# A change to a kernel

A Trainium2 kernel in raw Bass. Each change is traced through the code before it is run; then its result is given, and at the end why.

## The inputs

From the reference program:

~~~python
D_MODEL = 1024
BATCH = 1
SEQ = 256
DEPTH = 2
DEC_BATCH = 8
DEC_SEQ = 4
PAST_LEN = 2048
PAGE_SIZE = 128
D_MIX = 2 * D_MODEL
D_POOL = D_MIX // 4
POOL_WINDOWS = (2, 4, 8, 16)
POOL_GROUPS = len(POOL_WINDOWS)
POOL_GROUP = D_POOL // POOL_GROUPS
POOL_BUF = max(POOL_WINDOWS) - 1
D_SSM = D_MIX - D_POOL
HEAD_DIM = 64
N_HEADS = D_SSM // HEAD_DIM
N_GROUPS = 4
HEADS_PER_GROUP = N_HEADS // N_GROUPS
D_STATE = 128
CONV_W = 4
CHUNK = 128
D_XBC = D_SSM + 2 * N_GROUPS * D_STATE
D_IN_PROJ = D_POOL + D_SSM + D_XBC + N_HEADS
D_FF = 2816
N_EXPERTS = 8
TOP_K = 2
D_FF_EXPERT = 2816
N_DENSE = (DEPTH + 1) // 2
N_MOE = DEPTH // 2
ALPHA = (2.0 * DEPTH) ** 0.25
BETA = (8.0 * DEPTH) ** -0.25
LN_EPS = 1e-5
RMS_EPS = 1e-6
kernel_name = "pool_ssd_hybrid_decode_step"
~~~

The reference program's inputs, by name, type and shape:

~~~text
x_prompt: float32 [1, 256, 1024]
x_sample: float32 [8, 4, 1024]
state_pool: float32 [2, 8, 15, 512]
state_conv: float32 [2, 8, 3, 2560]
state_ssm: float32 [2, 8, 24, 64, 128]
w_in: float32 [2, 1024, 4632]
conv_w: float32 [2, 4, 2560]
conv_b: float32 [2, 2560]
dt_bias: float32 [2, 24]
A_log: float32 [2, 24]
D_skip: float32 [2, 24]
ssm_norm_w: float32 [2, 1536]
pool_w: float32 [2, 4, 128, 128]
pool_scale: float32 [2, 512]
w_out: float32 [2, 2048, 1024]
ln1_g: float32 [2, 1024]
ln1_b: float32 [2, 1024]
ln2_g: float32 [2, 1024]
ln2_b: float32 [2, 1024]
ffn_w_gate: float32 [1, 1024, 2816]
ffn_w_up: float32 [1, 1024, 2816]
ffn_w_down: float32 [1, 2816, 1024]
router_w: float32 [1, 1024, 8]
router_b: float32 [1, 8]
moe_w_gate: float32 [1, 8, 1024, 2816]
moe_w_up: float32 [1, 8, 1024, 2816]
moe_w_down: float32 [1, 8, 2816, 1024]
~~~

## The kernel

This version passes the check below. Parts that the changes do not touch are left out, as marked.

~~~python
from contextlib import ExitStack
import numpy as np
import concourse.bass as bass
from concourse import mybir
F32 = mybir.dt.float32
F32R = mybir.dt.float32r
I32 = mybir.dt.int32
ALU = mybir.AluOpType
ACT = mybir.ActivationFunctionType
AX = mybir.AxisListType
P = 128
D = 1024
SEQ = 256
NB, DL = 8, 4
NS = NB * DL
T = SEQ + NS
KD = D // P
D_POOL, D_SSM, N_STATE, N_GRP, NH, HD = 512, 1536, 128, 4, 24, 64
D_XBC = D_SSM + 2 * N_GRP * N_STATE
D_IN = D_POOL + D_SSM + D_XBC + NH
CW = 4
HIST = CW - 1
PB = 15
WINDOWS = (2, 4, 8, 16)
D_FF = 2816
NE = 8
DEPTH = 2
ALPHA = (2.0 * DEPTH) ** 0.25
LN_EPS, RMS_EPS = 1e-5, 1e-6
XT = D_XBC // P
ST = D_SSM // P
GT = ST // N_GRP
MT = (D_POOL + D_SSM) // P
FT = D_FF // P
HG = NH // N_GRP
# ... lines 36 to 40 left out
PLINE = PB + SEQ + NB * PSEG
# ... lines 42 to 78 left out
assert U_EXP % RING == 0
C_ID, C_TRI, C_TRI2, C_ONES, C_BLK2, C_STRI, C_IOTA = (i * P for i in range(7))
C_REV = 7 * P
C_INVC = C_REV + NE
# ... lines 83 to 85 left out
def shape_constants():
# ... lines 87 to 96 left out
    c[:, C_REV:C_REV + NE] = NE - np.arange(NE)[None, :]
# ... lines 98 to 103 left out
R_CW, R_CB, R_NW, R_PS, R_A = 0, CW * XT, CW * XT + XT, CW * XT + XT + ST, CW * XT + XT + ST + N_GRP
R_L1G, R_L1B, R_L2G, R_L2B, R_B = 0, KD, 2 * KD, 3 * KD, 4 * KD
class Unit:
    def __init__(self, k, it=0, per=0):
        assert per % RING == 0
        self.slot = k % RING
        self.n = k + per * it if per else k
        self.round = k // RING + (per // RING) * it if per else k // RING
    @property
    def multiplied(self):
        return self.n + RING + 1
class Count:
    def __init__(self, sem):
        self.sem, self.n, self.it, self.per = sem, 0, 0, 0
# ... lines 118 to 121 left out
class _Loop:
# ... lines 123 to 129 left out
    def __exit__(self, *error):
        c = self.c
        if error[0] is None:
            assert c.n - self.start == self.new[1], (c.n - self.start, self.new[1])
# ... lines 134 to 137 left out
        self.engine, self.own, self.last = engine, Count(sem), None
# ... lines 139 to 142 left out
        self.last = c
# ... lines 144 to 146 left out
def trunk(nc, x_prompt, x_sample, state_pool, state_conv, state_ssm, w_in, conv_w, conv_b, dt_bias, A_log, D_skip,
          ssm_norm_w, pool_w, pool_scale, w_out, ln1_g, ln1_b, ln2_g, ln2_b, ffn_w_gate, ffn_w_up, ffn_w_down,
          router_w, router_b, moe_w_gate, moe_w_up, moe_w_down, consts,
          y_prompt, y_sample, pool_p, conv_p, ssm_p, pool_s, conv_s, ssm_s):
    with ExitStack() as ctx:
        base = -(-nc.sbuf_base // 64) * 64
        end = nc.sbuf_usable_end
        def at(name, shape, offset, dt=F32):
            size = 4 * int(np.prod(shape[1:]))
            assert offset % 32 == 0, name
            assert base + offset + size <= end, (name, base + offset + size, end)
            return nc.alloc_sbuf_tensor_at(name, shape, dt, offset=base + offset)
        sems = {}
        def sem(name):
            if name not in sems:
                sems[name] = ctx.enter_context(nc.semaphore(name))
            return sems[name]
# ... lines 164 to 178 left out
        y = m2.take("y", [P, ST, T])
        utail = m2.take("utail", [P, N_GRP, (NB + 1) * PB])
        assert m2.o <= m.o
        cst = m.take("cst", [P, C_N])
        par_a = [m.take(f"par_a{l}", [P, R_A]) for l in range(DEPTH)]
        par_b = [m.take(f"par_b{l}", [P, R_B]) for l in range(DEPTH)]
        bias_h = [m.take(f"bias_h{l}", [P, NH]) for l in range(DEPTH)]
        alog = [m.take(f"alog{l}", [P, NH]) for l in range(DEPTH)]
        dsk = [m.take(f"dsk{l}", [P, ST]) for l in range(DEPTH)]
        dskb = [m.take(f"dskb{l}", [P, NH]) for l in range(DEPTH)]
        wdt = [m.take(f"wdt{l}", [P, KD, NH]) for l in range(DEPTH)]
        plw = m.take("plw", [P, N_GRP, P])
        rw = m.take("rw", [P, KD, NE])
        rb = m.take("rb", [P, NE])
        dts = {n: m.take("dt_" + n, [P, 3, NH]) for n in
               ("v", "a", "e", "s", "s2", "p", "dt", "dtA", "cum", "tot", "ew", "etot")}
        expA = m.take("expA", [P, NH])
# ... lines 196 to 198 left out
        selc = m.take("selc", [P, NH], F32R)
# ... lines 200 to 204 left out
        zs = m.take("zs", [P, ST, T])
        o_conv = m.o - arena
        conv = m.take("conv", [P, XT, CLINE])
        o_pad = m.o - arena
        xpad = m.take("xpad", [P, XT, CLINE])
# ... lines 210 to 212 left out
        histc = ar(o_h).take("histc", [NB * HIST, D_XBC])
        win_a = m.take("win_a", [P, N_GRP, PLINE])
        win_b = m.take("win_b", [P, N_GRP, PLINE])
        histp = ar(m.o - arena).take("histp", [NB * PB, D_POOL])
        pdiff = m.take("pdiff", [P, N_GRP, T])
        ctail = m.take("ctail", [P, XT, (NB + 1) * HIST])
        xact = ar(o_pad).take("xact", [P, XT, T])
        m = ar(o_conv)
        ecp = m.take("ecp", [P, ST, P + NS])
# ... lines 222 to 228 left out
        assert m4.o <= m.o
        xdt = m.take("xdt", [P, D_SSM])
        assert m3.o <= m.o
# ... lines 232 to 235 left out
        assert m3.o - arena <= o_pad
        assert m.o - arena <= o_pad
        m = ar(o_pad + 4 * XT * T)
# ... lines 239 to 241 left out
        hout = ar(o_dec).take("hout", [P, ST, P])
# ... lines 243 to 247 left out
        sq = ar(0).take("sq", [P, ST, T])
# ... lines 249 to 260 left out
        assert m.o - arena <= o_h
        m = ar(0)
        xin = m.take("xin", [P, 3, D])
        prow = [m.take(f"prow{l}", [P, 2, P]) for l in range(DEPTH)]
# ... lines 265 to 281 left out
        rt = {n: m.take("rt_" + n, [P, 3, NE]) for n in ("lg", "c1", "oh1", "lg2", "c2", "oh2", "G", "M", "t")}
        posm = m.take("posm", [P, 3, NE + 1])
# ... lines 284 to 286 left out
        bank = [ctx.enter_context(nc.psum_tensor(f"bank{i}", [P, 512], F32)) for i in range(8)]
# ... lines 288 to 313 left out
            last.then_inc(split_done, 1)
        def three(out, wh, wl, mh, ml, start, stop):
            nc.tensor.matmul(out, wh, mh, start=start, stop=False, skip_group_check=True)
            nc.tensor.matmul(out, wh, ml, start=False, stop=False, skip_group_check=True)
            return nc.tensor.matmul(out, wl, mh, start=False, stop=stop, skip_group_check=True)
        def three_t(out, xh_, xl_, wh, wl, start, stop):
            nc.tensor.matmul(out, xh_, wh, start=start, stop=False, skip_group_check=True)
            nc.tensor.matmul(out, xl_, wh, start=False, stop=False, skip_group_check=True)
            return nc.tensor.matmul(out, xh_, wl, start=False, stop=stop, skip_group_check=True)
        def zero(out, n, m_=P):
            nc.tensor.matmul(out, zer[:, 0:m_], zer[:, 0:1].to_broadcast([P, n]), start=True, stop=False, skip_group_check=True)
        def add(out, a, b, stop=False):
            return nc.tensor.matmul(out, a, b, start=False, stop=stop, skip_group_check=True)
        def view(t, w):
            return t[:, :].rearrange("p (k c) -> p k c", c=w)
        wv = [w_in[l].rearrange("(k p) c -> p k c", p=P) for l in range(DEPTH)]
        gv = ffn_w_gate[0].rearrange("(k p) c -> p k c", p=P)
        uv = ffn_w_up[0].rearrange("(k p) c -> p k c", p=P)
        ov = [w_out[l].rearrange("(k p) c -> p k c", p=P) for l in range(DEPTH)]
        dv = ffn_w_down[0].rearrange("(k p) c -> p k c", p=P)
        egv = moe_w_gate[0].rearrange("e (k p) c -> e p k c", p=P)
        euv = moe_w_up[0].rearrange("e (k p) c -> e p k c", p=P)
        edv = moe_w_down[0].rearrange("e (k p) c -> e p k c", p=P)
        XCOL = D_POOL + D_SSM
        NL = DEPTH * 12 + 3
        block = ctx.enter_context(nc.Block())
        @block.sync
        def _(sp):
            q = sem("x_loaded")
# ... lines 343 to 356 stand in the diff
                with sp.Fori(0, 2) as i:
                    for j in range(3):
                        load(Unit(b + 12 + j, i, 3), 256, wv[l][:, :, bass.ds(D_POOL + 256 * j + 768 * i, 256)])
                b += U_WIN
                for j in range(U_WOUT):
                    if j == RING:
                        sp.wait_ge(sem("tail_stored"), 64 * (l + 1))
                        for t in range(ST):
                            if t >= 3:
                                sp.wait_ge(sem(f"state_out{t % 3}"), 16 * (4 * l + t // 3))
                            sp.dma_start(h0[t % 3][:, :, :],
                                         state_ssm[l].rearrange("b h p n -> (h p) b n")[P * t:P * t + P])\
                                .then_inc(sem(f"state_in{t % 3}"), 16)
                    load(Unit(b + j), D, ov[l][:, 2 * j:2 * j + 2, :])
                b += U_WOUT
                if l == 0:
                    with sp.Fori(0, 3) as i:
                        for j in range(6):
                            load(Unit(b + j, i, 6), 256,
                                 (gv, uv)[j % 2][:, :, bass.ds(768 * i + 256 * (j // 2), 256)])
                    for j in range(18, U_GU):
                        load(Unit(b + j), 256, (gv, uv)[j % 2][:, :, 256 * (j // 2):256 * (j // 2) + 256])
                    b += U_GU
                    with sp.Fori(0, 3) as i:
                        for j in range(3):
                            load(Unit(b + j, i, 3), D, dv[:, bass.ds(2 * j + 6 * i, 2), :])
                    for j in range(9, U_DN):
                        load(Unit(b + j), D, dv[:, 2 * j:2 * j + 2, :])
            def expert(j, u, e):
# ... lines 386 to 389 left out
                else:
                    e = bass.ds(e, 1)
                if kind == "d":
                    src = (edv[e, :, f0 // P:f0 // P + 4, 512 * h:512 * h + 512] if h < 2 else
                           edv[e, :, f0 // P:f0 // P + 2, :])
                    load(u, 512 if h < 2 else D, src.rearrange("e p k c -> p (e k) c"))
                else:
                    v = egv if kind == "g" else euv
                    src = v[e, :, 4 * h:4 * h + 4, f0:f0 + w] if h < 2 else v[e, :, :, f0:f0 + w]
                    load(u, w, src.rearrange("e p k c -> p (e k) c"))
            with sp.Fori(0, NE) as e:
                for j in range(U_EXP):
                    expert(j, Unit(U_MOE + j, e, U_EXP), e)
            for j in range(AHEAD):
                expert(j, Unit(U_MOE + NE * U_EXP + j), 0)
            sp.wait_ge(sem("count_ready"), 1)
            over = sp.value_load(cnti[0:1, 0:1], min_val=0, max_val=T)
            with sp.If(over > P):
                for r in range(2):
                    b = U_MOE + NE * U_EXP * (1 + r)
                    with sp.Fori(0, NE - 1) as e:
                        for j in range(AHEAD, U_EXP + AHEAD):
                            expert(j % U_EXP, Unit(b + j, e, U_EXP), e + j // U_EXP)
                    for j in range(AHEAD, U_EXP + AHEAD):
                        expert(j % U_EXP, Unit(b + (NE - 1) * U_EXP + j), (NE - 1 + j // U_EXP) % NE)
            for a in range(3):
                sp.wait_ge(sem("out_ready"), a + 1)
                if a < 2:
                    sp.dma_start(y_prompt[0, P * a:P * a + P, :], acc[:, a, :]).then_inc(sem("y_stored"), 16)
                else:
                    sp.dma_start(y_sample.rearrange("b t d -> (b t) d"), acc[0:NS, 2, :])\
                      .then_inc(sem("y_stored"), 16)
            sp.wait_ge(sem("y_stored"), 48)
        def tile_out(l, n):
            return TILE_BANKS + 2 * U_WIN * l + n
        @block.gpsimd
        def _(pool):
            ev = Order(pool, sem("pool_did"))
            mem = Count(sem("padded"))
# ... lines 429 to 435 left out
            for l in range(DEPTH):
# ... lines 437 to 442 left out
                pool.dma_start(histc[:, :], state_conv[l].rearrange("b k c -> (b k) c")).then_inc(sem("hist_in"), 16)
                pool.dma_start(histp[:, :], state_pool[l].rearrange("b k c -> (b k) c")).then_inc(sem("hist_in"), 16)
                if l:
                    pool.wait_ge(sem("plo_done"), N_GRP)
                    pool.dma_start(plw[:, :, :], pool_w[l].rearrange("g c d -> c g d")).then_inc(sem("plw_in"), 16)
# ... lines 448 to 453 left out
                pool.wait_ge(sem("tile_out"), tile_out(l, XT))
# ... lines 455 to 461 left out
                pool.wait_ge(sem("tile_out"), tile_out(l, XT + N_GRP))
# ... lines 463 to 474 left out
                for b in range(3):
# ... lines 476 to 478 left out
                    for g in range(N_GRP):
                        k = 4 * q + g
                        if g == 2:
# ... lines 482 to 488 left out
                            ev.did(nc.gpsimd.tensor_tensor(
                                wx[0:n, :].rearrange("p (h d) -> p h d", d=HD), xdt[0:n, :].rearrange("p (h d) -> p h d", d=HD),
                                dts["ew"][0:n, b, :].unsqueeze(2).to_broadcast([n, NH, HD]), ALU.mult), wxm)
                        pool.wait_ge(sem("decay_exp"), k + 1)
                        ev.did(nc.gpsimd.tensor_tensor(
                            dec[g % 2][0:n, :, 0:n], dec[g % 2][0:n, :, 0:n],
                            cbT[0:n, g:g + 1, 0:n].to_broadcast([n, HG, n]), ALU.mult), decm)
# ... lines 496 to 498 left out
                def blocked(g):
                    if g:
                        pool.wait_ge(sem("update_mm"), ST * l + GT * g)
# ... lines 502 to 505 left out
                    ev.did(nc.gpsimd.tensor_tensor(
                        bblk[0:NS, :, :], btok[0:NS, g:g + 1, :].to_broadcast([NS, NB, P]),
                        cst[0:NS, C_BM:C_BM + NB].unsqueeze(2).to_broadcast([NS, NB, P]), ALU.mult), blkm)
                def alone(g):
                    if g:
                        pool.wait_ge(sem("yoff_mm"), ST * l + GT * g)
                    elif l:
                        pool.wait_ge(sem("yoff_mm"), ST * l)
                    ev.did(nc.gpsimd.tensor_copy(calone[:, :].rearrange("p (b x) -> p b x", b=NB)[:, :, 0:DL],
                                                 by_sample(xact[:, ST + N_GRP + g, SEQ:T])), alm)
                def summed(g):
                    pool.wait_ge(sem("sq_done"), 5 * l + g + 1)
                    for t in (1, 2):
                        if t == 2:
                            ev.sync()
                        ev.did(nc.gpsimd.tensor_tensor(sq[:, GT * g, 0:SEQ], sq[:, GT * g, 0:SEQ],
                                                       sq[:, GT * g + t, 0:SEQ], ALU.add), sqm if t == 2 else None)
                for g in range(N_GRP):
                    blocked(g)
                    alone(g)
                    if g:
                        summed(g - 1)
                summed(N_GRP - 1)
                for j in range(3):
                    pool.wait_ge(sem(f"state_out{j}"), 16 * (ST // 3) * (l + 1))
                pool.wait_ge(sem("hout_stored"), 16 * (l + 1))
            pool.wait_ge(sem("x_ready"), 32)
            pool.dma_start(gbc[:, :], ln2_g[1:2, :].to_broadcast([P, D])).then_inc(sem("ln_bc"), 16)
            pool.dma_start(bbc[:, :], ln2_b[1:2, :].to_broadcast([P, D])).then_inc(sem("ln_bc"), 16)
        @block.scalar
        def _(act):
            A = nc.scalar
            ev = Order(act, sem("act_did"))
            C = {}
            def did(ins, name=None):
                if name is None:
                    return ev.did(ins)
                if name not in C:
                    C[name] = Count(sem(name))
                return ev.did(ins, C[name])
            for name, n in (("tile_out", TILE_BANKS),):
# ... lines 547 to 574 stand in the diff
                act.wait_ge(sem("xt_turned"), k + 1)
                did(A.copy(xT[:, k, :], bank[k][:, 0:T]))
                did(A.copy(xh[:, k, :], bank[k][:, 0:T]), "x_done")
            for j in range(AHEAD):
                split_hi(act, Unit(j))
            act.wait_ge(sem("in_loaded"), 16 * NL)
            for l in range(DEPTH):
                act.wait_ge(sem("par_turned"), l + 1)
                did(A.copy(par_a[l][:, :], bank[6 + l][:, 0:R_A]))
                did(A.copy(par_b[l][:, :], bank[6 + l][:, R_A:R_A + R_B]), "params_done")
                for h in range(2):
                    w = slice(HD * h, HD * h + HD)
                    did(A.copy(dsk[l][w, :], dskb[l][w, h:NH:2]))
            did(A.activation(expA[:, :], alog[0][:, :], ACT.Exp), "params_ready")
            for l in range(DEPTH):
                b = L_BASE[l]
                act.wait_ge(sem("padded"), 1 + 2 * (l + 1))
                act.wait_ge(sem("hist_turned"), 2 * l + 1)
                did(A.copy(xpad[:, :, CS0:CS0 + NB * CSEG].rearrange("p c (b k) -> p c b k", k=CSEG)[:, :, :, 0:HIST],
                           bank[6][:, 0:XT * NB * HIST].rearrange("p (c b k) -> p c b k", b=NB, k=HIST)), "hist_done")
                act.wait_ge(sem("hist_turned"), 2 * l + 2)
                did(A.copy(upad[:, :, PS0:PS0 + NB * PSEG].rearrange("p g (b k) -> p g b k", k=PSEG)[:, :, :, 0:PB],
                           bank[7][:, 0:N_GRP * NB * PB].rearrange("p (g b k) -> p g b k", b=NB, k=PB)), "hist_done")
                def conv_in(u, j, c):
                    act.wait_ge(used, u.multiplied)
                    for h in range(2):
                        o = bank[2 * j + h]
                        cc = bass.ds(c + h, 1)
                        did(A.copy(xpad[:, cc, HIST:HIST + SEQ], o[:, 0:SEQ]))
                        did(A.copy(xpad[:, cc, CS0:CS0 + NB * CSEG].rearrange(
                            "p a (b k) -> p (a b) k", k=CSEG)[:, :, HIST:CSEG], by_sample(o[:, SEQ:T])))
                        ev.sync()
                        did(A.activation(conv[:, cc, 0:COUT], xpad[:, cc, 0:COUT], ACT.Identity,
                                         scale=par_a[l][:, bass.ds(c + h + R_CW, 1)],
                                         bias=par_a[l][:, bass.ds(c + h + R_CB, 1)]), "tile_out")
                with act.Fori(0, 3) as i:
                    with C["tile_out"].loop(i, 6, 3), ev.own.loop(i, 12, 3):
# ... lines 612 to 616 left out
                for j in range(2):
                    split_hi(act, Unit(b + 10 + j + AHEAD))
                    act.wait_ge(used, Unit(b + 10 + j).multiplied)
                    for h in range(2):
# ... lines 621 to 623 left out
                        did(A.copy(upad[:, g, PS0:PS0 + NB * PSEG].rearrange("p (b k) -> p b k", k=PSEG)[:, :, PB:],
                                   by_sample(o[:, SEQ:T])), "tile_out")
                def packed(c):
                    act.wait_ge(sem("conv_done"), XT * l + c + 1)
# ... lines 628 to 630 left out
                def pooled(g):
                    act.wait_ge(sem("pool_mm"), N_GRP * l + g + 1)
                    did(A.activation(plo[:, g, :], bank[6 + g % 2][:, 0:T], ACT.Copy,
                                     scale=par_a[l][:, R_PS + g:R_PS + g + 1]), "plo_done")
                act.wait_ge(sem("tails_packed"), 18 * l + 9)
                for j in range(6):
                    split_hi(act, Unit(b + 12 + j + AHEAD))
                    if j == 0:
                        act.wait_ge(sem("dt_a"), l + 1)
                        did(A.activation(dts["e"][:, :, :], dts["a"][:, :, :], ACT.Exp, scale=-1.0), "dt_e")
                        if l:
                            did(A.activation(expA[:, :], alog[l][:, :], ACT.Exp), "dt_e")
                    for c in range(4 * j, min(4 * j + 4, XT)):
                        packed(c)
                    act.wait_ge(used, Unit(b + 12 + j).multiplied)
                    for h in range(2):
                        did(A.activation(zs[:, 2 * j + h, :], bank[2 * (j % 3) + h][:, 0:T], ACT.Silu), "tile_out")
                    if j == 2:
                        act.wait_ge(sem("cum_mm"), l + 1)
                        did(A.copy(cumT[0:NH, :], bank[6][0:NH, 0:T]))
                        did(A.copy(cumTh[0:NH, :], bank[6][0:NH, 0:T]), "cumh")
# ... lines 652 to 692 left out
                def by_token(g):
                    act.wait_ge(sem("yoff_mm"), ST * l + GT * g + GT)
# ... lines 695 to 697 left out
                def store(t):
                    act.wait_ge(sem("state_new"), ST * l + t + 1)
# ... lines 700 to 705 left out
                for t in range(ST):
                    act.wait_ge(sem("h0_turned"), ST * l + t + 1)
                    if t >= 2:
                        act.wait_ge(sem("yoff_mm"), ST * l + t - 1)
# ... lines 710 to 720 left out
                store(ST - 1)
# ... lines 722 to 736 left out
                def norm(v):
# ... lines 738 to 742 left out
                    off = R_L2B if v % 2 else R_L1B
                    for d in range(KD):
# ... lines 745 to 747 left out
                        did(A.activation(xh[:, d, :], res[:, d, :], ACT.Identity, bias=bias), "x_done")
                norm(2 * l)
                b += U_WOUT
                if l == 0:
# ... lines 752 to 758 left out
                    with act.Fori(0, 3) as i:
                        with ev.own.loop(i, 3, 3), C.setdefault("silu_done", Count(sem("silu_done"))).loop(i, 3, 3), \
                                C.setdefault("hh_done", Count(sem("hh_done"))).loop(i, 3, 3):
                            for j in range(3):
# ... lines 763 to 765 left out
                                upper(FFN_SET[j], bass.ds(6 * i + 2 * j, 2), 3 * i + j)
# ... lines 767 to 772 left out
                    with act.Fori(0, 3) as i:
# ... lines 774 to 824 left out
            def items(base):
                names = dict(xgh_done=2, back_done=2, hTh_done=6, gate_done=6, yh_done=2)
                with act.Fori(0, NE) as e:
                    with ExitStack() as loops:
                        for name, per in names.items():
                            loops.enter_context(C.setdefault(name, Count(sem(name))).loop(e, per, NE))
                        item(e + base, U_MOE + base * U_EXP, e, U_EXP)
                outputs(Unit(U_MOE + (base + NE) * U_EXP - 1).multiplied)
# ... lines 833 to 836 left out
            with act.If(over > P):
                for r in range(2):
                    items(NE * (r + 1))
# ... lines 840 to 844 left out
        def _(dve):
# ... lines 846 to 864 left out
            for k in range(KD):
                dve.wait_ge(sem("x_done"), k + 1)
# ... lines 867 to 869 left out
            for l in range(DEPTH):
# ... lines 871 to 873 left out
                dve.wait_ge(sem("padded"), 1 + 2 * (l + 1))
                dve.wait_ge(sem("params_ready"), 1)
                def conv_tile(c, cc, nth):
                    dve.wait_ge(sem("tile_out"), tile_out(l, nth + 1))
                    for k in range(1, CW):
                        if k > 1:
                            ev.sync()
                        did(V.scalar_tensor_tensor(conv[:, c, 0:COUT], xpad[:, c, k:k + COUT],
                                                   pa[:, cc(R_CW + XT * k)], conv[:, c, 0:COUT], ALU.mult, ALU.add),
                            "conv_done" if k == CW - 1 else None)
                with dve.Fori(0, 3) as i:
                    with loop(i, 3, conv_done=6), ev.own.loop(i, 12, 3):
                        for j in range(3):
                            split_lo(dve, Unit(b + j + AHEAD, i, 3))
                            for h in range(2):
                                c = 6 * i + 2 * j + h
                                conv_tile(bass.ds(c, 1), lambda r, c=c: bass.ds(c + r, 1), c)
# ... lines 891 to 897 left out
                did(V.tensor_tensor(D3["v"], bank[7][:, 0:72].rearrange("p (b h) -> p b h", b=3),
                                    bias_h[l][:, :].unsqueeze(1).to_broadcast([P, 3, NH]), ALU.add))
# ... lines 900 to 922 left out
                did(V.scalar_tensor_tensor(D3["dtA"], D3["dt"], -1.0,
                                           expA[:, :].unsqueeze(1).to_broadcast([P, 3, NH]), ALU.mult, ALU.mult),
# ... lines 925 to 940 left out
                for j in range(6):
                    split_lo(dve, Unit(b + 12 + j + AHEAD))
                    if j == 0:
                        dve.wait_ge(sem("tile_out"), tile_out(l, XT + N_GRP))
                        src, L = upad, PLINE
                        for step, w in enumerate(WINDOWS):
# ... lines 947 to 949 left out
                            did(V.tensor_tensor(out[:, step:N_GRP, lo_:L], src[:, step:N_GRP, lo_:L],
                                                src[:, step:N_GRP, lo_ - half:L - half], ALU.add))
                            ev.sync()
                            src = out
                    for g in ((0,), (1,), (2, 3), (), (), ())[j]:
                        pooling(g, WINDOWS[g])
                    if j == 3:
# ... lines 957 to 962 left out
                        did(V.tensor_tensor(cumTl[0:NH, :], cumT[0:NH, :], cumTh[0:NH, :].bitcast(F32), ALU.subtract),
                            "cuml")
                for bl in range(3):
                    n = P if bl < 2 else NS
                    q = 3 * l + bl
                    def exponents(g):
# ... lines 969 to 972 left out
                        for x in range(HG):
                            h = HG * g + x
                            src = bank[2 * (g % 2) + x // 4][0:n, n * (x % 4):n * (x % 4) + n]
                            did(V.tensor_scalar(dec[g % 2][0:n, x, 0:n], src, dts["cum"][0:n, bl, h:h + 1], 0.0,
                                                ALU.subtract, ALU.min), "seg_ready" if x == HG - 1 else None)
                    for j in range(3):
# ... lines 979 to 982 left out
                        did(V.tensor_tensor(xdt[0:n, 512 * j:512 * j + 512].rearrange("p (h d) -> p h d", d=HD),
                                            bank[4 + j][0:n, :].rearrange("p (h d) -> p h d", d=HD),
                                            dts["dt"][0:n, bl, 8 * j:8 * j + 8].unsqueeze(2)
                                            .to_broadcast([n, 8, HD]), ALU.mult), "xdt_ready")
# ... lines 987 to 990 left out
                    did(V.tensor_tensor(cbT[0:n, :, 0:n], bank[4][0:n, 0:4 * n].rearrange("p (g c) -> p g c", g=4),
                                        (tri if bl < 2 else tri2)[0:n, 0:n].unsqueeze(1).to_broadcast([n, 4, n]),
# ... lines 993 to 995 left out
                    if bl == 1:
# ... lines 997 to 1007 left out
                        did(V.tensor_tensor(hv, hv, dts["etot"][:, 1, :].unsqueeze(2).to_broadcast([P, NH, HD]),
# ... lines 1009 to 1015 left out
                for t in range(ST):
                    dve.wait_ge(sem("h0_turned"), ST * l + t + 1)
                    dve.wait_ge(sem("update_mm"), ST * l + t + 1)
# ... lines 1019 to 1029 left out
                yt = ytmp[:, :].rearrange("p (t c) -> p t c", t=ST)
                ys = y[:, :, SEQ:T]
                did(V.tensor_tensor(yt, xact[:, 0:ST, SEQ:T], dsk[l][:, :].unsqueeze(2).to_broadcast([P, ST, NS]),
# ... lines 1033 to 1037 left out
                did(V.tensor_tensor(yt, bank[7][:, 0:ST * NS].rearrange("p (t c) -> p t c", t=ST),
# ... lines 1039 to 1064 left out
                for g in range(N_GRP):
# ... lines 1066 to 1068 left out
                    for t in range(GT * g, GT * g + GT):
                        did(V.scalar_tensor_tensor(y[:, t, :], y[:, t, :], pa[:, R_NW + t:R_NW + t + 1],
# ... lines 1071 to 1079 left out
                def norm(v, end_unit):
# ... lines 1081 to 1089 left out
                    for h in range(2):
                        half = res[:, 4 * h:4 * h + 4, :]
                        did(V.scalar_tensor_tensor(half, bank[0][:, 0:T].unsqueeze(1).to_broadcast([P, 4, T]),
# ... lines 1093 to 1098 left out
                    off = R_L2G if v % 2 else R_L1G
                    def low(d):
                        dve.wait_ge(sem("x_done"), KD * (v + 1) + d + 1)
# ... lines 1102 to 1110 left out
                for j in range(3):
                    dve.wait_ge(sem(f"state_out{j}"), 16 * (ST // 3) * (l + 1))
                norm(2 * l, Unit(b - 1))
                if l == 0:
# ... lines 1115 to 1124 left out
                    with dve.Fori(0, 3) as i:
                        with loop(i, 3, hf_done=3, hl_done=3), ev.own.loop(i, 3, 3):
                            for j in range(3):
# ... lines 1128 to 1131 left out
                                lower(FFN_SET[j], bass.ds(6 * i + 2 * j, 2), 3 * i + j)
# ... lines 1133 to 1139 left out
                    with dve.Fori(0, 3) as i:
# ... lines 1141 to 1148 left out
            def wide(name):
                return r3[name][:, 0:3].unsqueeze(2).to_broadcast([P, 3, NE])
            for j in range(3):
                dve.wait_ge(sem(f"state_out{j}"), 16 * (ST // 3) * DEPTH)
# ... lines 1153 to 1162 left out
            did(V.tensor_tensor(R["lg"], bank[6][:, 0:3 * NE].rearrange("p (a e) -> p a e", a=3),
                                rb[:, :].unsqueeze(1).to_broadcast([P, 3, NE]), ALU.add))
            rev = cst[:, C_REV:C_REV + NE].unsqueeze(1).to_broadcast([P, 3, NE])
# ... lines 1166 to 1194 left out
            did(V.tensor_tensor(R["M"], R["M"], cst[:, C_VAL:C_VAL + 3].unsqueeze(2).to_broadcast([P, 3, NE]),
                                ALU.mult), "marks_ready")
            dve.wait_ge(sem("pos_mm"), 1)
            did(V.scalar_tensor_tensor(posm[:, :, 0:NE], bank[7][:, 0:3 * NE].rearrange("p (a e) -> p a e", a=3), 1.0,
                                       R["M"], ALU.add, ALU.mult))
            did(V.tensor_reduce(r3["r1"][:, 3:4], bank[7][:, 64:64 + NE], AX.X, ALU.max))
            ev.sync()
            did(V.tensor_scalar(posm[:, :, NE:NE + 1], posm[:, :, 0:1], -1.0 - P, None, ALU.add))
            ev.sync()
            did(V.tensor_scalar(posm[:, :, 0:NE], posm[:, :, 0:NE], -1.0, None, ALU.add))
# ... lines 1205 to 1226 left out
            def item(it, s, b, e, per):
# ... lines 1228 to 1234 left out
                for j in range(U_EXP):
# ... lines 1236 to 1239 left out
                    if j == J_PICK:
                        dve.wait_ge(sem("back_mm"), it + 1)
                        choose(bass.ds(e + 1, 1))
# ... lines 1243 to 1258 left out
            def items(base, r):
                with dve.Fori(0, NE) as e:
                    with loop(e, NE, pick_ready=3, xgl_done=2, hTl_done=6, h_ready=6, yl_done=2, acc_added=6):
                        item(e + base, e + base + r, U_MOE + base * U_EXP, e, U_EXP)
                s = base + NE + r
# ... lines 1264 to 1272 left out
            with dve.If(over > P):
                for r in range(2):
                    did(V.tensor_scalar(posm[:, :, :], posm[:, :, :], -float(P), None, ALU.add), "posm_next")
                    ev.sync()
                    items(NE * (r + 1), r + 1)
            dve.wait_ge(sem("ln_bc"), 32)
            for a in range(3):
                n = P if a < 2 else NS
                for h in range(2):
                    did(V.bn_stats(r3[f"st{h}"][0:n, 0:6], acc[0:n, a, 512 * h:512 * h + 512]))
                    ev.sync()
                    did(V.tensor_copy(stat[0:n, 6 * h:6 * h + 6], r3[f"st{h}"][0:n, 0:6]))
                ev.sync()
                did(V.bn_aggr(r3["mv"][0:n, 0:2], stat[0:n, :]))
                ev.sync()
                did(V.tensor_scalar(r3["rs"][0:n, a:a + 1], r3["mv"][0:n, 1:2], LN_EPS, None, ALU.add), "fin_var")
                dve.wait_ge(sem("fin_sqrt"), a + 1)
                did(V.reciprocal(r3["rs"][0:n, a:a + 1], r3["rs"][0:n, a:a + 1]))
                ev.sync()
                did(V.scalar_tensor_tensor(acc[0:n, a, :], acc[0:n, a, :], r3["mv"][0:n, 0:1], gbc[0:n, :],
                                           ALU.subtract, ALU.mult))
                ev.sync()
                did(V.scalar_tensor_tensor(acc[0:n, a, :], acc[0:n, a, :], r3["rs"][0:n, a:a + 1], bbc[0:n, :],
                                           ALU.mult, ALU.add), "out_ready")
        @block.tensor
        def _(pe):
            M = nc.tensor
            def mm(out, a, b_, start=True, stop=True):
                return M.matmul(out, a, b_, start=start, stop=stop, skip_group_check=True)
            def turn(out, in_, k=P):
                return M.transpose(out, in_, ident[0:k, 0:k])
            M.sem_inc(used, RING)
            pe.wait_ge(sem("x_loaded"), 48)
            for k in range(KD):
                for a in range(3):
# ... lines 1308 to 1329 stand in the diff
                    for h in range(2):
                        for k in range(KD):
                            wh = view(hi[u.slot], 256)[:, k, P * h:P * h + P]
                            wl = view(lo[u.slot], 256)[:, k, P * h:P * h + P]
                            if h == 0:
# ... lines 1335 to 1344 stand in the diff
                    n = P if a < 2 else NS
                    for k in range(KD):
                        last = add(bank[7][0:n, NH * a:NH * a + NH], xT[:, k, P * a:P * a + n], wdt[l][:, k, :],
                                   stop=(a == 2 and k == KD - 1))
                last.then_inc(sem("dt_mm"), 1)
                with pe.Fori(0, 2) as i:
                    for j in range(3):
                        columns(Unit(b + 9 + j, i, 3), 2 * j,
                                lambda: pe.wait_ge(sem("tile_out"), tile_out(l, 18 + 6 * i + 2 * j - 4)))
                pe.wait_ge(sem("dtA_ready"), l + 1)
                dA = dts["dtA"]
                for a in range(3):
                    mm(bank[7][:, 128 + NH * a:128 + NH * a + NH], tri if a < 2 else tri2, dA[:, a, :])
                    mm(bank[7][:, 256 + NH * a:256 + NH * a + NH], ones if a < 2 else blk2, dA[:, a, :])
                    n = P if a < 2 else NS
                    last = mm(bank[6][0:NH, P * a:P * a + n], dA[:, a, :], (tri if a < 2 else tri2)[:, 0:n])
                last.then_inc(sem("cum_mm"), 1)
                for j in range(3):
                    columns(Unit(b + 15 + j), 2 * j,
                            lambda: pe.wait_ge(sem("tile_out"), tile_out(l, 30 + 2 * j - 4)))
                    if j:
                        pe.wait_ge(sem("pdiff_done"), N_GRP * (l + 1))
                        pe.wait_ge(sem("cumh"), l + 1)
                        pe.wait_ge(sem("cuml"), l + 1)
                        if l:
                            pe.wait_ge(sem("plw_in"), 16)
                        if j == 2:
                            pe.wait_ge(sem("plo_done"), N_GRP * l + 2)
                        for g in (2 * j - 2, 2 * j - 1):
                            mm(bank[6 + g % 2][:, 0:T], plw[:, g, :], pdiff[:, g, :]).then_inc(sem("pool_mm"), 1)
                pe.wait_ge(sem("tile_out"), tile_out(l, 2 * U_WIN))
                for c in range(XT):
                    last = turn(bank[c // 4][0:27, P * (c % 4):P * (c % 4) + P], ctail[:, c, :])
# ... lines 1378 to 1380 left out
                for g in range(N_GRP):
                    last = turn(bank[5][0:NB * PB, P * g:P * g + P], utail[:, g, PB:PB * (NB + 1)])
                last.then_inc(sem("tail_turned"), 1)
                pe.wait_ge(sem("plo_done"), N_GRP * (l + 1))
                for g in range(N_GRP):
                    last = turn(bank[6][0:PB, P * g:P * g + P], utail[:, g, 0:PB])
                last.then_inc(sem("tail_turned"), 1)
                pe.wait_ge(sem("xact_done"), XT * (l + 1))
                pe.wait_ge(sem("cuml"), l + 1)
                pe.wait_ge(sem("tail_out"), 7 * (l + 1))
                for bl in range(3):
# ... lines 1392 to 1399 left out
                    for t in range(ST):
                        last = turn(bank[4 + t // 4][0:n, P * (t % 4):P * (t % 4) + P], xact[:, t, w])
                        if t % 4 == 3:
                            last.then_inc(sem("x_turned"), 1)
                    for g in range(N_GRP):
                        last = turn(bank[7][0:n, P * g:P * g + P], xact[:, ST + g, w])
# ... lines 1406 to 1410 left out
                    def sums(g):
                        if g >= 2:
                            pe.wait_ge(sem("seg_ready"), 4 * q + g - 1)
                        for x in range(HG):
                            o = bank[2 * (g % 2) + x // 4][:, n * (x % 4):n * (x % 4) + n]
                            s_ = selc[:, HG * g + x:HG * g + x + 1].to_broadcast([P, P])
# ... lines 1417 to 1428 left out
                    def decays(g):
                        if g:
                            pe.wait_ge(sem("ecp_done"), N_GRP * l + g)
                        for t in range(GT * g, GT * g + GT):
                            for h in range(2):
                                last = mm(bank[7][HD * h:HD * h + HD, (P + NS) * (t % GT):(P + NS) * (t % GT + 1)],
                                          cst[:, C_ID + 2 * t + h:C_ID + 2 * t + h + 1].to_broadcast([P, HD]),
# ... lines 1436 to 1439 left out
                    for g in range(N_GRP):
                        last = mm(bank[4][0:n, n * g:n * g + n], xact[:, ST + g, w], xact[:, ST + N_GRP + g, w])
# ... lines 1442 to 1451 left out
                    if bl == 1:
                        for g in range(N_GRP):
                            if g >= 2:
                                pe.wait_ge(sem("yoff1_done"), N_GRP * l + g - 1)
                            for t in range(GT):
                                last = mm(bank[(6, 4)[g % 2]][:, P * t:P * t + P], hT[:, P * (GT * g + t):P * (GT * g + t) + P],
                                          xact[:, ST + N_GRP + g, w])
# ... lines 1459 to 1466 left out
                for t in range(ST):
                    last = turn(bank[4 + t // 4][:, P * (t % 4):P * (t % 4) + P], hT[:, P * t:P * t + P])
# ... lines 1469 to 1472 left out
                def state_turned(t):
                    pe.wait_ge(sem(f"state_in{t % 3}"), 16 * (4 * l + t // 3 + 1))
                    if t >= 2:
                        pe.wait_ge(sem("h0T_ready"), ST * l + t - 1)
                    for i in range(NB):
                        last = turn(bank[2 * (t % 2) + i // 4][:, P * (i % 4):P * (i % 4) + P], h0[t % 3][:, i, :])
                    last.then_inc(sem("h0_turned"), 1)
                def outputs_turned(g):
                    pe.wait_ge(sem("yst_ready"), N_GRP * l + g + 1)
                    for t in range(GT * g, GT * g + GT):
                        last = turn(bank[7][:, NS * t:NS * t + NS], yst[g % 2][:, P * (t % GT):P * (t % GT) + P], NS)
# ... lines 1484 to 1487 left out
                for t in range(ST):
                    pe.wait_ge(sem("bblk_ready"), N_GRP * l + t // GT + 1)
                    if t:
                        pe.wait_ge(sem("state_new"), ST * l + t)
# ... lines 1492 to 1494 left out
                    if t + 1 < ST:
                        state_turned(t + 1)
                    pe.wait_ge(sem("h0T_ready"), ST * l + t + 1)
# ... lines 1498 to 1512 left out
                def rows(u, mh, ml, k0, start, stop):
                    pe.wait_ge(split_done, u.n + RING + 1)
                    for kk in range(2):
                        for d in range(KD):
                            wh = view(hi[u.slot], D)[:, kk, P * d:P * d + P]
                            wl = view(lo[u.slot], D)[:, kk, P * d:P * d + P]
                            kx = bass.ds(k0 + kk, 1) if not isinstance(k0, int) else slice(k0 + kk, k0 + kk + 1)
# ... lines 1520 to 1541 left out
                if l == 0:
                    def pair(un, s, need):
                        pe.wait_ge(sem("hf_done"), need)
                        for x in range(2):
                            columns(un(x), 4 * s + 2 * x, lambda: None, KD)
                    with pe.Fori(0, 3) as i:
# ... lines 1548 to 1556 left out
                    with pe.Fori(0, 3) as i:
# ... lines 1558 to 1563 left out
            zero(bank[6][:, 0:3 * NE], 3 * NE)
            for k in range(KD):
                pe.wait_ge(sem("x_done"), 3 * KD + k + 1)
                for a in range(3):
                    n = P if a < 2 else NS
                    last = turn(bank[2 * a + k // 4][0:n, P * (k % 4):P * (k % 4) + P], xT[:, k, P * a:P * a + n])
                    if k % 4 == 3:
                        last.then_inc(sem("tok_turned"), 1)
                for a in range(3):
                    n = P if a < 2 else NS
                    last = add(bank[6][0:n, NE * a:NE * a + NE], xT[:, k, P * a:P * a + n], rw[:, k, :],
# ... lines 1575 to 1578 left out
            zero(bank[7][:, 0:64 + NE], 64 + NE)
            for a in range(3):
                for b_ in range(a):
                    add(bank[7][:, NE * a:NE * a + NE], ones, Mk[:, b_, :])
                add(bank[7][:, NE * a:NE * a + NE], stri, Mk[:, a, :])
                last = add(bank[7][:, 64:64 + NE], ones, Mk[:, a, :], stop=(a == 2))
# ... lines 1585 to 1604 left out
            def clear_outputs():
                for h in range(2):
                    for w in range(2):
                        mm(bank[5 + h][:, 256 * w:256 * w + 256], zer[:, 0:P], zer[:, 0:1].to_broadcast([P, 256]))
            def item(it, s, b, e, per):
# ... lines 1610 to 1613 left out
                def turns(c):
# ... lines 1615 to 1617 left out
                    for f in range(FCH[c][1] // P):
                        last = turn(bank[4][:, P * f:P * f + P], hex_[c % 2][:, P * f:P * f + P])
                    last.then_inc(sem("hT_mm"), 1)
                for j in range(U_EXP):
# ... lines 1622 to 1656 left out
                    if j == J_BACK:
                        pe.wait_ge(sem("acc_added"), 6 * s + 7)
                        for a in range(3):
                            n = P if a < 2 else NS
                            turn(bank[7][:, P * a:P * a + n], pick[0:n, a, :].bitcast(F32), n)
                        for a in range(3):
                            last = mm(bank[7][:, T:T + 1], pick[:, a, :].bitcast(F32), rt["G"][:, a, bass.ds(e, 1)],
# ... lines 1664 to 1668 left out
            def items(base, r):
                with pe.Fori(0, NE) as e:
                    item(e + base, e + base + r, U_MOE + base * U_EXP, e, U_EXP)
                s = base + NE + r
# ... lines 1673 to 1681 left out
            with pe.If(over > P):
                for r in range(2):
                    clear_outputs()
                    items(NE * (r + 1), r + 1)
_INS = ['x_prompt', 'x_sample', 'state_pool', 'state_conv', 'state_ssm', 'w_in', 'conv_w', 'conv_b', 'dt_bias',
        'A_log', 'D_skip', 'ssm_norm_w', 'pool_w', 'pool_scale', 'w_out', 'ln1_g', 'ln1_b', 'ln2_g', 'ln2_b',
        'ffn_w_gate', 'ffn_w_up', 'ffn_w_down', 'router_w', 'router_b', 'moe_w_gate', 'moe_w_up', 'moe_w_down']
_OUTS = [(1, SEQ, D), (NB, DL, D), (DEPTH, 1, PB, D_POOL), (DEPTH, 1, HIST, D_XBC), (DEPTH, 1, NH, HD, N_STATE),
         (DEPTH, NB, PB, D_POOL), (DEPTH, NB, HIST, D_XBC), (DEPTH, NB, NH, HD, N_STATE)]
# ... lines 1691 to 1704 left out
~~~

## The check

Each version is built for the chip and then run in the instruction-level simulator with its race detector on. The run must end, and the outputs must be finite and agree with the reference within bounds. A version can fail by a data race, a semaphore race, a deadlock, NaN or inf, wrong values, a read of memory that it has not written, or a refusal by the build. The simulator fills memory that was never written with NaN and refuses most reads of bytes that still belong to an earlier tile. The race detector takes semaphore waits and drains, with what follows from them, as order. Queue order serves between TensorE's matmuls and transposes, except in the row-tile case below; on another engine it does not order a compute instruction's write after an earlier compute instruction's read, whatever the distance. It also counts as data races, when nothing orders them, two engines on one PSUM bank and 32-partition quadrant, reads included; two matmuls from different row tiles of one tiling mode into one bank and quadrant; and two Pool instructions in which different Q7 cores both read or both write the same 16 partitions, the cores being counted from each operand's start partition. A wait on an engine's compute instruction covers its earlier compute instructions. Most reads of SBUF or PSUM bytes last written under another tensor's name are refused, padding included.

## Change 1, to the kernel above

~~~diff
--- before.py
+++ after.py
@@ -343,14 +343,41 @@
             sp.dma_start(cst[:, :], consts).then_inc(q, 16)
             sp.dma_start(xin[:, 0:2, :], x_prompt[0].rearrange("(a p) d -> p a d", p=P)).then_inc(q, 16)
             sp.dma_start(xin[0:NS, 2, :], x_sample.rearrange("b t d -> (b t) d")).then_inc(q, 16)
+            def small_parameters():
+                q = sem("in_loaded")
+                loads = 0
+                def first(out, src):
+                    nonlocal loads
+                    sp.dma_start(out, src).then_inc(q, 16)
+                    loads += 1
+                for l in range(DEPTH):
+                    for row, src, n in ((R_CW, conv_w[l].rearrange("k (t p) -> (k t) p", p=P), CW * XT),
+                                        (R_CB, conv_b[l].rearrange("(t p) -> t p", p=P), XT),
+                                        (R_NW, ssm_norm_w[l].rearrange("(t p) -> t p", p=P), ST),
+                                        (R_PS, pool_scale[l].rearrange("(t p) -> t p", p=P), N_GRP)):
+                        first(prow[l][row:row + n, 0, :], src)
+                    for row, src in ((R_L1G, ln1_g), (R_L1B, ln1_b), (R_L2G, ln2_g), (R_L2B, ln2_b)):
+                        first(prow[l][row:row + KD, 1, :], src[l].rearrange("(t p) -> t p", p=P))
+                    first(bias_h[l][:, :], dt_bias[l:l + 1, :].to_broadcast([P, NH]))
+                    first(alog[l][:, :], A_log[l:l + 1, :].to_broadcast([P, NH]))
+                    first(dskb[l][:, :], D_skip[l:l + 1, :].to_broadcast([P, NH]))
+                    first(wdt[l][:, :, :], wv[l][:, :, D_IN - NH:D_IN])
+                first(rw[:, :, :], router_w[0].rearrange("(k p) e -> p k e", p=P))
+                first(rb[:, :], router_b[0:1, :].to_broadcast([P, NE]))
+                first(plw[:, :, :], pool_w[0].rearrange("g c d -> c g d"))
+                assert loads == NL, loads
             def load(u, w, src):
                 sp.wait_ge(split_done, u.n + 1)
                 sp.dma_start(view(raw[u.slot], w), src).then_inc(landed[u.slot], 16)
             for l in range(DEPTH):
                 b = L_BASE[l]
-                with sp.Fori(0, 3) as i:
+                for j in range(3):
+                    load(Unit(b + j), 256, wv[l][:, :, XCOL + 256 * j:XCOL + 256 * j + 256])
+                if l == 0:
+                    small_parameters()
+                with sp.Fori(0, 2) as i:
                     for j in range(3):
-                        load(Unit(b + j, i, 3), 256, wv[l][:, :, bass.ds(XCOL + 256 * j + 768 * i, 256)])
+                        load(Unit(b + 3 + j, i, 3), 256, wv[l][:, :, bass.ds(XCOL + 256 * (3 + j) + 768 * i, 256)])
                 load(Unit(b + 9), 256, wv[l][:, :, XCOL + 2304:XCOL + 2560])
                 for j in range(2):
                     load(Unit(b + 10 + j), 256, wv[l][:, :, 256 * j:256 * j + 256])
@@ -547,28 +574,6 @@
                 A.sem_inc(sem(name), n)
                 C[name] = Count(sem(name))
                 C[name].n = n
-            q = sem("in_loaded")
-            loads = 0
-            def first(out, src):
-                nonlocal loads
-                act.dma_start(out, src).then_inc(q, 16)
-                loads += 1
-            for l in range(DEPTH):
-                for row, src, n in ((R_CW, conv_w[l].rearrange("k (t p) -> (k t) p", p=P), CW * XT),
-                                    (R_CB, conv_b[l].rearrange("(t p) -> t p", p=P), XT),
-                                    (R_NW, ssm_norm_w[l].rearrange("(t p) -> t p", p=P), ST),
-                                    (R_PS, pool_scale[l].rearrange("(t p) -> t p", p=P), N_GRP)):
-                    first(prow[l][row:row + n, 0, :], src)
-                for row, src in ((R_L1G, ln1_g), (R_L1B, ln1_b), (R_L2G, ln2_g), (R_L2B, ln2_b)):
-                    first(prow[l][row:row + KD, 1, :], src[l].rearrange("(t p) -> t p", p=P))
-                first(bias_h[l][:, :], dt_bias[l:l + 1, :].to_broadcast([P, NH]))
-                first(alog[l][:, :], A_log[l:l + 1, :].to_broadcast([P, NH]))
-                first(dskb[l][:, :], D_skip[l:l + 1, :].to_broadcast([P, NH]))
-                first(wdt[l][:, :, :], wv[l][:, :, D_IN - NH:D_IN])
-            first(rw[:, :, :], router_w[0].rearrange("(k p) e -> p k e", p=P))
-            first(rb[:, :], router_b[0:1, :].to_broadcast([P, NE]))
-            first(plw[:, :, :], pool_w[0].rearrange("g c d -> c g d"))
-            assert loads == NL, loads
             act.wait_ge(sem("x_loaded"), 48)
             did(A.copy(selc[:, :], cst[:, C_ID:C_ID + NH]))
             for k in range(KD):
@@ -1308,22 +1313,8 @@
                     n = P if a < 2 else NS
                     last = turn(bank[k][:, P * a:P * a + n], xin[0:n, a, P * k:P * k + P], n)
                 last.then_inc(sem("xt_turned"), 1)
-            pe.wait_ge(sem("in_loaded"), 16 * NL)
-            pe.wait_ge(sem("x_done"), KD)
-            for l in range(DEPTH):
-                turn(bank[6 + l][:, 0:R_A], prow[l][0:R_A, 0, :], R_A)
-                turn(bank[6 + l][:, R_A:R_A + R_B], prow[l][0:R_B, 1, :], R_B).then_inc(sem("par_turned"), 1)
-            pe.wait_ge(sem("params_done"), DEPTH)
-            pe.wait_ge(sem("padded"), 1)
             for l in range(DEPTH):
                 b = L_BASE[l]
-                pe.wait_ge(sem("hist_in"), 32 * (l + 1))
-                for c in range(XT):
-                    last = turn(bank[6][:, 24 * c:24 * c + 24], histc[:, P * c:P * c + P], 24)
-                last.then_inc(sem("hist_turned"), 1)
-                for g in range(N_GRP):
-                    last = turn(bank[7][:, 120 * g:120 * g + 120], histp[:, P * g:P * g + P], 120)
-                last.then_inc(sem("hist_turned"), 1)
                 def columns(u, j, free, x0=KD * 2 * l):
                     pe.wait_ge(split_done, u.n + RING + 1)
                     free()
@@ -1335,10 +1326,29 @@
                                 pe.wait_ge(sem("x_ready"), x0 + k + 1)
                             last = three(bank[j + h][:, 0:T], wh, wl, xh[:, k, :], xl[:, k, :], k == 0, k == KD - 1)
                     last.then_inc(used, 1)
-                with pe.Fori(0, 3) as i:
+                for j in range(3):
+                    columns(Unit(b + j), 2 * j, lambda: pe.wait_ge(sem("tile_out"), tile_out(l, 2 * j - 4)))
+                    if j == 0:
+                        if l == 0:
+                            pe.wait_ge(sem("in_loaded"), 16 * NL)
+                            pe.wait_ge(sem("x_done"), KD)
+                            for i in range(DEPTH):
+                                turn(bank[6 + i][:, 0:R_A], prow[i][0:R_A, 0, :], R_A)
+                                turn(bank[6 + i][:, R_A:R_A + R_B], prow[i][0:R_B, 1, :], R_B)\
+                                    .then_inc(sem("par_turned"), 1)
+                            pe.wait_ge(sem("params_done"), DEPTH)
+                            pe.wait_ge(sem("padded"), 1)
+                        pe.wait_ge(sem("hist_in"), 32 * (l + 1))
+                        for c in range(XT):
+                            last = turn(bank[6][:, 24 * c:24 * c + 24], histc[:, P * c:P * c + P], 24)
+                        last.then_inc(sem("hist_turned"), 1)
+                        for g in range(N_GRP):
+                            last = turn(bank[7][:, 120 * g:120 * g + 120], histp[:, P * g:P * g + P], 120)
+                        last.then_inc(sem("hist_turned"), 1)
+                with pe.Fori(0, 2) as i:
                     for j in range(3):
-                        columns(Unit(b + j, i, 3), 2 * j,
-                                lambda: pe.wait_ge(sem("tile_out"), tile_out(l, 6 * i + 2 * j - 4)))
+                        columns(Unit(b + 3 + j, i, 3), 2 * j,
+                                lambda: pe.wait_ge(sem("tile_out"), tile_out(l, 6 * i + 2 * j + 2)))
                 pe.wait_ge(sem("hist_done"), 2 * (l + 1))
                 zero(bank[7][:, 0:72], 72)
                 for a in range(3):
~~~

### Trace

1. The hunks in order.
- SP: defines `small_parameters()`, which holds the 27 `in_loaded` DMAs (`prow`, `bias_h`, `alog`, `dskb`, `wdt`, `rw`, `rb`, `plw`). The first three `w_in` loads are peeled out of `Fori(0, 3)`, the function is called at l == 0, and the rest becomes `Fori(0, 2)`.
- ACT: loses the same 27 DMAs.
- PE prologue: loses the waits on `in_loaded`, `x_done`, `params_done` and `padded` and the parameter transposes (banks 6, 7); the head of each layer loses the `hist_in` wait and the history transposes (banks 6, 7).
- PE loop: three static `columns` calls on banks 0 to 5, with the removed work placed after j == 0, then `Fori(0, 2)` with index +3.

2. SP values. `load` waits `split_done >= u.n + 1`. `Unit` asserts `per % RING == 0`, units with per = 3 exist, and the code works with three slots, so RING is 3. `columns` waits `u.n + RING + 1`, so the semaphore is preset by RING on a line left out. Units 0, 1, 2 need 1, 2, 3, all met by the preset. Unit 3 needs 4, which is unit 0 split. Can SP block before issuing the small loads? No: only units 0 to 2 precede them.

3. SP indices. New `Unit(b + 3 + j, i, 3)` gives n = b+3+j+3i: first b+3, then b+4 and b+5, last b+8. Columns are `XCOL + 256 * (3 + j) + 768 * i`: first XCOL+768, last XCOL+2048 to 2304, and `Unit(b + 9)` continues at 2304. Slot (b+3+j) % 3 equals the old slot for the same n. `round` is k//3 + i, again the old value. This closes.

4. Does the `l` loop inside `small_parameters` disturb the outer `l`, or its `q` the outer `q`? Both are local to the function, and `loads` is reached by `nonlocal` one level up. Count: per layer 4 + 4 + 4 = 12, twice, plus 3 is 27 = NL. The total is 16·27, and readers wait for that full total, so the order among the DMAs does not matter. The Trainium skill's page on DMA says that only the full increment shows the data landed; no intermediate value is used.

5. Readers of the small loads. ACT has `act.wait_ge(sem("in_loaded"), 16 * NL)` before `alog` and `dskb`. PE keeps the same wait before `prow`, and `wdt`, `plw` and `rw` are read later in PE order. DVE reads `bias_h` and `rb` after `params_ready`, which ACT raises after its wait. The Pool's later write of `plw` waits `plo_done`, which follows PE's read. Each is covered.

6. PE start, column 0 of l = 0. It used to follow `x_done >= 8`. Banks 0 to 7 are the x transposes, read by `A.copy(xT[:, k, :], bank[k]...)` and the `xh` copy. Can unit 0 write bank 0 or 1 while ACT still reads it? In `columns`, h == 0 waits `x_ready >= k + 1` before the product for k. `x_ready` comes from DVE after `dve.wait_ge(sem("x_done"), k + 1)`; its body is left out. With k = 0, `x_done >= 1` means both ACT reads of bank 0 are complete, and DVE's work for k = 0 is too. h == 1 writes bank 1 only after h == 0 has waited `x_ready >= 8`, so all eight banks are free. Units 1 and 2 on banks 2 to 5 follow. This closes at the `x_ready` wait.

7. Operands of column 0: `hi`/`lo` of unit 0 under `split_done >= 4`, and `xh`, `xl` under `x_ready`. xh[:, k, :] is filled from 0:T = 288 = 128 + 128 + 32 transposed columns. Was `padded >= 1` needed here? No operand of `three` is `zer` or a padded buffer; the first `zero(bank[7]...)` still comes after that wait.

8. Cycle at l = 0. PE column 0 needs unit 0 split. ACT runs `for j in range(AHEAD): split_hi(act, Unit(j))` before it waits on `in_loaded` and `par_turned`. DVE's first low splits are on left-out lines; the conv loop splits only `b + j + AHEAD`, so units below AHEAD are split by lines not printed, either side of the `x_done` loop, and the printed `params_ready` wait comes inside the l loop. Nothing printed places them after `params_ready`. PE column 0 then completes and turns the parameters; ACT copies them and raises `params_done` to 2. PE waits for 2, then `padded >= 1`, then history. ACT waits `hist_turned`, then conv. Unit 1, if AHEAD were 1, would be split after `hist_turned`, which PE raises before column 1. No cycle is seen.

9. Banks 6 and 7. The two `turn`s for i = 0 write bank 6, for i = 1 bank 7, after `x_done >= 8` and `x_ready >= 8`. ACT may copy bank 6 after `par_turned >= 1` while PE writes bank 7: different banks. History goes into bank 6 only after `params_done >= 2`; `A.copy(par_b...)` carries that increment and covers the `par_a` copy. While ACT copies the history from bank 6, PE may write bank 7, and then banks 2 and 3: different banks. `hist_done >= 2 * (l + 1)` still precedes `zero(bank[7]...)`.

10. Does anyone use `used >= 4` as proof that `prow` or history was turned, which PE order used to give? ACT's `conv_in` waits `used`, but ACT has by then waited `par_turned` 1 and 2 and both `hist_turned` values. DVE's `conv_tile` waits `tile_out`, raised by ACT afterwards, plus `params_ready`. The Pool's printed waits on `tile_out(l, XT)` come later still. SP's unit loads touch `raw` only. The later issue of `prow` writes adds no competing writer in printed lines: arena writes by ACT begin after `par_turned`.

11. Layer 1. Column 0 now runs before `hist_in >= 64`. Who last read banks 0 and 1? DVE's norm reads bank 0; ACT's norm may read either. x0 = 16, so the first product waits `x_ready >= 17`, which follows `x_done >= 17`, the ACT output of norm(1). Both engines' earlier reads are then complete. History transposes into 6 and 7 come later than before on the same queue, so their old guards still precede them.

12. Cycle at l = 1. ACT waits `padded` and `hist_turned >= 3` at the head of the layer; PE raises 3 after column 0 of that layer. That column needs the layer's first unit split. Each stage splits `... + AHEAD`, so the last FFN-down units would have split the next layer's first AHEAD units before this head (the FFN lines are partly left out). DVE's conv loop at l = 1 has the same offset in print. PE's column 0 does not wait on the Pool, so `hist_in` cannot hold it. No cycle.

13. Bank reuse counts. Static j waits `tile_out(l, 2j - 4)`: -4, -2, 0. The loop waits 6i+2j+2: first 2, last 12, equal to the old 6(i+1)+2j-4. Unit 3 (banks 0, 1) at offset 2 needs tiles 0 and 1 released, correct. Unit 8 (banks 4, 5) at offset 12 needs tiles up to 11, correct. The lambdas are called at once inside `columns`, so `j`, and the rebinding of `i`, do no harm. `columns` is defined before its first use.

14. Weighing. No fault is found. The riskiest new access is unit 0's first matmul into banks 0 and 1 without `x_done >= 8`; it is closed by `pe.wait_ge(sem("x_ready"), x0 + k + 1)`. The remaining doubt is the unseen place of DVE's first splits. The forecast is a pass.

Verdict before the run: it passes the check (chance of passing: 88 in 100).

### Result

The version passed the check.

## Why change 1 passed

A near version deadlocked:

~~~text
DeadlockException: Deadlock detected!
simulate(): machine quiescent with 51 timeline(s) still parked — deadlock:
  core 0 I-1415: parked on SemWait { wait: SyncWait { sync_type: semaphore, id: 129, ant_name: Some("tile_out"), wait_mode: sem_ge_imm, wait_value: Some(26), wait_reg: None }, receive_overhead_ns: 35 }
  core 0 I-14670: parked on SemWait { wait: SyncWait { sync_type: semaphore, id: 103, ant_name: Some("split_done"), wait_mode: sem_ge_reg, wait_value: None, wait_reg: Some("SP_tmp_257") }, receive_overhead_ns: 0 }
[cut]
~~~

From that version to this one:

~~~diff
--- before.py
+++ after.py
@@ -1333,7 +1333,8 @@
                             pe.wait_ge(sem("in_loaded"), 16 * NL)
                             pe.wait_ge(sem("x_done"), KD)
-                            for l in range(DEPTH):
-                                turn(bank[6 + l][:, 0:R_A], prow[l][0:R_A, 0, :], R_A)
-                                turn(bank[6 + l][:, R_A:R_A + R_B], prow[l][0:R_B, 1, :], R_B).then_inc(sem("par_turned"), 1)
+                            for i in range(DEPTH):
+                                turn(bank[6 + i][:, 0:R_A], prow[i][0:R_A, 0, :], R_A)
+                                turn(bank[6 + i][:, R_A:R_A + R_B], prow[i][0:R_B, 1, :], R_B)\
+                                    .then_inc(sem("par_turned"), 1)
                             pe.wait_ge(sem("params_done"), DEPTH)
                             pe.wait_ge(sem("padded"), 1)
~~~

The build holds because the moved parameter transposes no longer disturb the layer number. They now stand inside the PE's `for l in range(DEPTH)`, and their own loop counts with `i`. The lines after it still read `l`: `pe.wait_ge(sem("hist_in"), 32 * (l + 1))` asks for 32 in layer 0, which the Pool's first `histc` and `histp` loads supply.

The near version used `for l in range(DEPTH)` there, and Python leaves `l` at 1. In layer 0 the wait then asks for 64. The second pair of history loads comes in the Pool's next trip, after `pool.wait_ge(sem("tile_out"), tile_out(l, XT))`. With XT = 20 that wait is `TILE_BANKS` + 20; the printed `wait_value: Some(26)` fits it if `TILE_BANKS` is 6, so I-1415 is likely this Pool wait. `tile_out` cannot advance: ACT needs `hist_turned`, which PE raises only after `hist_in`. SP's `split_done` wait is likely a follower. The cut message does not show PE's wait.

Had PE got past, the column lambdas would also have used layer 1's `tile_out` values (not run). The deciding rule is Python scoping plus in-order waits, read from the code.

The earlier column 0 itself is kept safe by `x_ready` before its first product.

On a chip. No chip run of this version is shown, and a pass in the simulator leaves that open.

The trace in hindsight. The forecast was right. Steps 6, 8, 9 and 13 carry it: bank reuse through `x_ready`, no cycle around the moved transposes, and unchanged `tile_out` offsets (2 to 12). Step 4 tested shadowing of `l` only in `small_parameters`. The place where the near version broke, the PE loop, got only step 13's remark on "the rebinding of `i`"; that `l` must survive for `32 * (l + 1)` was never stated. RING = 3 in step 2, DVE's first splits in step 8, norm's bank reads in step 11 and the FFN splits in step 12 rested on left-out lines or a guess. The pass settles, for the simulator, the doubt about the first splits and the suspected cycles.

To carry over. When a Python loop is moved inside another loop that emits instructions, check that its variable does not rebind the outer one, and recompute each later wait value that uses the outer name.
